# A change to a kernel

A Trainium2 kernel in Tile. Each change is traced through the code before it is run; then its result is given, and at the end why.

## The inputs

From the reference program:

~~~python
D_MODEL = 1024
BATCH = 1
SEQ = 256
DEPTH = 2
CTX_LEN = 256
GRID_W = 64
EPS = 1e-6
N_MOD = 6
HEAD_DIM = 64
ATTN_WIDTH = D_MODEL // 2
N_HEADS = ATTN_WIDTH // HEAD_DIM
N_KV_HEADS = 2
Q_PER_KV = N_HEADS // N_KV_HEADS
ROPE_THETA = 10000.0
ATTN_BLOCK = 128
SSD_WIDTH = D_MODEL - ATTN_WIDTH
SSD_HEAD_DIM = 64
SSD_HEADS = SSD_WIDTH // SSD_HEAD_DIM
SSD_GROUPS = 2
HEADS_PER_GROUP = SSD_HEADS // SSD_GROUPS
D_STATE = 128
CONV_WIDTH = 5
SSD_CHUNK = 128
D_FF = -(-8 * D_MODEL // (3 * 256)) * 256
Q_DIM = N_HEADS * HEAD_DIM
KV_DIM = N_KV_HEADS * HEAD_DIM
BC_DIM = SSD_GROUPS * D_STATE
XBC_DIM = SSD_WIDTH + 2 * BC_DIM
IN_DIM = Q_DIM + 2 * KV_DIM + SSD_WIDTH + XBC_DIM + SSD_HEADS
IN_SPLITS = (Q_DIM, Q_DIM + KV_DIM, Q_DIM + 2 * KV_DIM, Q_DIM + 2 * KV_DIM + SSD_WIDTH,
             Q_DIM + 2 * KV_DIM + SSD_WIDTH + XBC_DIM)
N_HEADS_2 = D_MODEL // HEAD_DIM
N_KV_HEADS_2 = 4
GROUP = N_HEADS_2 // N_KV_HEADS_2
RMS_EPS = 1e-6
NEG_INF = -1e30
def setup_inputs(seed=0):
    out = dict(first_inputs(seed))
    for name, value in second_inputs(seed + 1).items():
        if name != "x":
            out[name + "_2"] = value
    return out
def setup_inputs(seed=0):
    import zlib
    import numpy as np
    out = dict(_drawn_inputs(seed))
    spreads = {}
    factors = {'q_norm': 8.0,
     'k_norm': 8.0,
     'conv_b': 3.399,
     'd_skip': 2.742,
     'attn_gain_2': 3.714,
     'b_ada_2': 3.697,
     'kv_gain_2': 8.0,
     'b_kv_ada_2': 8.0,
     'cmp_pe_k_2': 5.642}
    for name, (base, spread) in spreads.items():
        noise = np.random.default_rng([zlib.crc32(name.encode()), seed]).standard_normal(out[name].shape)
        drawn = base * np.exp(spread * noise) if base else spread * noise
        out[name] = jnp.asarray(drawn.astype(out[name].dtype))
    for name, factor in factors.items():
        out[name] = (out[name] * factor).astype(out[name].dtype)
    return out
~~~

## The kernel

This version passes the check below. Parts that the changes do not touch are left out, as marked.

~~~python
import inspect
from contextlib import ExitStack, contextmanager
import numpy as np
import concourse.bass as bass
import concourse.tile as tile
from concourse import mybir
from concourse._compat import with_exitstack
F32 = mybir.dt.float32
F32R = mybir.dt.float32r
BF16 = mybir.dt.bfloat16
I32 = mybir.dt.int32
AF = mybir.ActivationFunctionType
ALU = mybir.AluOpType
AX = mybir.AxisListType
D = 1024
# ... lines 16 to 25 left out
C_ID, C_UF, C_UB, C_MF, C_MB = 0, 128, 256, 384, 512
# ... lines 27 to 43 left out
def shape_constants():
# ... lines 45 to 53 left out
    for t in range(2):
        tok = t * 128 + p
        ang = np.concatenate([(tok // 64)[:, None].astype(np.float32) * freqs,
                              (tok % 64)[:, None].astype(np.float32) * freqs], axis=1).astype(np.float64)
# ... lines 58 to 74 left out
class Prog:
# ... lines 76 to 99 left out
    def wk(self, *shape):
        n = int(np.prod(shape))
        t = self.wkp.tile([128, 520], F32, name="wk")[:, :n]
        if len(shape) == 1:
            return t
        names = "abc"[:len(shape)]
        return t.rearrange(f"p ({' '.join(names)}) -> p {' '.join(names)}", **dict(zip(names, shape)))
# ... lines 107 to 153 left out
    def setup(self):
# ... lines 155 to 158 left out
        self.ident = cons[:, C_ID:C_ID + 128]
        self.identr = self.cp.tile([128, 128], F32R, name="identr")
        nc.scalar.copy(self.identr, self.ident)
        self.ones = self.cp.tile([128, 128], F32, name="ones")
        nc.vector.memset(self.ones, 1.0)
# ... lines 164 to 171 left out
        for g in range(4):
            rows = self.wk(128)
            n = min(128, VEC_N - g * 128)
            nc.scalar.dma_start(rows[:n], a["vec"][g * 128:g * 128 + n])
            nc.tensor.transpose(pt[:, g * 128:g * 128 + n], rows[:n], self.ident[:n, :n])
# ... lines 177 to 192 left out
        for st, j, name in ((self.st1, 0, "c"), (self.st1, 1, "c_ctx"), (self.st2, 0, "c_2")):
            x = self.column(name)
            th = self.sm.tile([128, 8], F32, name="th")
            nc.scalar.activation(th, x, AF.Tanh, scale=0.5)
            nc.vector.tensor_scalar(th, th, 0.5, 0.5, op0=ALU.mult, op1=ALU.add)
# ... lines 198 to 216 left out
    def matvec_pe(self, w, c0, st, nd, dest, bname, boff):
# ... lines 218 to 229 left out
        for b in range(4):
            nc.tensor.transpose(pt[:, b * 128:b * 128 + 128], sb[:, b * 128:b * 128 + 128], self.ident)
# ... lines 232 to 238 left out
    def matvec_dve(self, w, c0, st, nd, dest, bname, boff):
        nc = self.nc
        accs = [self.mvp.tile([128, UNIT], F32, name="mv", bufs=4) for _ in range(2)]
        for hf in range(3 - nd):
            for k in range(KD):
                raw = self.matvec_unit(w, c0 + hf * UNIT, k)
                for cnd in range(nd):
                    acc = accs[hf + cnd]
                    with self.tc.issue_after(self.hold.ins) if self.hold else ExitStack():
                        if k == 0:
                            nc.vector.tensor_scalar(acc, raw, st[:, k, cnd:cnd + 1], None, op0=ALU.mult)
                        else:
                            nc.vector.scalar_tensor_tensor(acc, raw, st[:, k, cnd:cnd + 1], acc, op0=ALU.mult, op1=ALU.add)
                yield
        bank = self.bank("tr", 2)
        for g in range(4):
            nc.tensor.matmul(bank[32 * g:32 * g + 32, :], self.ones[:, 0:32], accs[g // 2][:, (g % 2) * 512:(g % 2) * 512 + 512],
# ... lines 256 to 259 left out
        for b in range(4):
            nc.tensor.transpose(pt[:, b * 128:b * 128 + 128], sb[:, b * 128:b * 128 + 128], self.ident)
# ... lines 262 to 268 left out
    def row_bcast(self, dst, col8):
        nc = self.nc
        for hf in range(2):
            b = self.bank()
            for k in range(4):
                kk = hf * 4 + k
                nc.tensor.matmul(b[:, k * 128:(k + 1) * 128], col8[:, kk:kk + 1].to_broadcast([128, 128]),
                                 self.ident, start=True, stop=True)
            self.evac(dst[:, hf * 512:hf * 512 + 512], b)
    def in_turn(self, name, op, after=None):
# ... lines 279 to 296 left out
    def unit(self, view, a, b, raw=None, after=None):
# ... lines 298 to 301 left out
        with self.tc.high_priority():
# ... lines 303 to 309 left out
            self.in_turn("hi", lambda: nc.scalar.copy(hl[:, 0], raw), after and after[0])
# ... lines 311 to 333 left out
    def rstd(self, ss, n, inv_n):
        nc = self.nc
        v, y, t = (self.small(name, n) for name in ("rs_v", "rs_y", "rs_t"))
        nc.vector.tensor_scalar(v, ss, inv_n, EPS, op0=ALU.mult, op1=ALU.add)
        nc.vector.tensor_scalar(t.bitcast(I32), v.bitcast(I32), 1, None, op0=ALU.logical_shift_right)
        nc.vector.tensor_scalar(y.bitcast(I32), t.bitcast(I32), -1.0, float(0x5F3759DF), op0=ALU.mult, op1=ALU.add)
        for _ in range(3):
            nc.vector.scalar_tensor_tensor(t, y, -0.5, y, op0=ALU.mult, op1=ALU.mult)
            nc.vector.tensor_mul(t, t, v)
            nc.vector.scalar_tensor_tensor(y, t, 1.5, y, op0=ALU.add, op1=ALU.mult)
# ... lines 344 to 348 left out
    def split_evac(self, hi, lo, src, scale=None, bias=None, keep=None):
# ... lines 350 to 354 left out
        if scale is None:
            nc.vector.tensor_copy(t, src)
        elif bias is None:
            nc.vector.tensor_scalar(t, src, scale, None, op0=ALU.mult)
        else:
            nc.vector.tensor_scalar(t, src, scale, bias, op0=ALU.mult, op1=ALU.add)
        nc.scalar.copy(hi, t)
        nc.vector.tensor_sub(lo, t, hi)
    def rs32(self, ss):
        v, r = self.sm.tile([128, 1], F32, name="rs_s", bufs=4), self.sm.tile([128, 1], F32, name="rs_r", bufs=4)
        self.nc.vector.scalar_tensor_tensor(v, ss[:, 0:1], D * EPS, ss[:, 1:2], op0=ALU.add, op1=ALU.add)
# ... lines 366 to 374 left out
    def prenorm(self, xs, dests):
# ... lines 376 to 380 left out
        for k0 in range(0, KD, per):
# ... lines 382 to 387 left out
            for A, sh, hT, col in dests:
                t = self.wk(per, n)
                for k in range(per):
                    kk = k0 + k
                    src = pt[:, k * n:k * n + n]
                    if k0 // per % 2:
                        nc.scalar.activation(t[:, k], src, AF.Identity, bias=sh[:, kk:kk + 1], scale=A[:, kk:kk + 1])
                    else:
                        nc.vector.tensor_scalar(t[:, k], src, A[:, kk:kk + 1], sh[:, kk:kk + 1], op0=ALU.mult, op1=ALU.add)
                hi, lo = (hT[:, i, k0:k0 + per, col:col + n] for i in range(2))
                nc.scalar.copy(hi, t)
                nc.vector.tensor_sub(lo, t, hi)
    def diagonal(self, x, r=None):
        d = self.sm.tile([128, 128], F32, name="diag", bufs=3)
        self.mark = self.nc.vector.tensor_scalar(d, self.ident, self.rs32(self.ssx[id(x)]) if r is None else r, 32.0,
                                                 op0=ALU.mult, op1=ALU.mult)
        return d
    def settle_pair(self, xs, srcs, row, post, w0):
# ... lines 406 to 410 left out
        def update(t, h):
            x = half(xs[t], h)
            if post:
                nc.vector.scalar_tensor_tensor(x, m[t, h], r[t], x, op0=ALU.mult, op1=ALU.add)
# ... lines 415 to 449 left out
    def settle(self, x, src, row, post):
# ... lines 451 to 460 left out
        if post:
            r = self.rs32(ss)
            for t, h in zip(m, self.halves(x)):
                nc.vector.scalar_tensor_tensor(h, t, r, h, op0=ALU.mult, op1=ALU.add)
# ... lines 465 to 471 left out
    def affine(self, w, sc):
        t = self.tiny("affine", 8)
        self.nc.vector.scalar_tensor_tensor(t, sc, 1.0, w, op0=ALU.add, op1=ALU.mult)
        return t
    def rope_tabs(self, dst, cos, sin, w=None, scale=1.0):
        nc = self.nc
        for h in range(2):
            nc.vector.tensor_scalar(dst[:, 0, h * 32:h * 32 + 32], cos, scale, None, op0=ALU.mult)
        nc.vector.tensor_scalar(dst[:, 1, 0:32], sin, -scale, None, op0=ALU.mult)
        nc.vector.tensor_scalar(dst[:, 1, 32:64], sin, scale, None, op0=ALU.mult)
# ... lines 482 to 485 left out
    def rope(self, dst, src, H, tab, out=None):
        nc = self.nc
        t2 = self.wk(8, 64)[:, :H]
        for h in range(2):
            nc.vector.tensor_mul(t2[:, :, h * 32:h * 32 + 32], src[:, :, 32 - h * 32:64 - h * 32],
                                 tab[:, 1, h * 32:h * 32 + 32].unsqueeze(1).to_broadcast([128, H, 32]))
        nc.vector.tensor_mul(dst, src, tab[:, 0].unsqueeze(1).to_broadcast([128, H, 64]))
# ... lines 493 to 495 left out
    def put_keys(self, pool, kS, d, H, t):
        nc = self.nc
        st = pool.tile([128, 2, H, 2, 64], F32R, name="kst")
        d2 = d.unsqueeze(2).to_broadcast([128, H, 2, 64])
        nc.scalar.copy(st[:, 0], d2)
        nc.vector.tensor_sub(st[:, 1], d2, st[:, 0])
        st = st.bitcast(F32)
        sl = slice(t * 128, t * 128 + 128)
        for i, copy in enumerate((nc.scalar.copy, nc.vector.tensor_copy)):
            p = self.bank("tr", 2)
            for h in range(H):
                nc.tensor.transpose(p[:, h * 128:h * 128 + 128], st[:, i, h].rearrange("p a d -> p (a d)"), self.ident)
            copy(kS[i][:, :, sl], p[:, :H * 128].rearrange("p (h n) -> p h n", h=H))
    def query_stack(self, pool, d, H):
        nc = self.nc
        qS = pool.tile([128, 8, 128], F32R, name="qS", bufs=2)[:, :H]
        for g in range(0, H, 4):
# ... lines 513 to 517 left out
            for h in range(4):
                nc.tensor.transpose(pt[:, h * 128:h * 128 + 128], st[:, h].rearrange("p a d -> p (a d)"), self.ident)
# ... lines 520 to 530 left out
    def attention_group(self, g, hb, nk, nkt, q_of, k_of, v_of, mask, o_of, sums):
        nc = self.nc
        st = {}
        def scores():
            sb = self.bank()
            if mask is not None:
                nc.tensor.matmul(sb[:, :hb * nk], self.identr, mask.unsqueeze(1).to_broadcast([128, hb, nk]),
# ... lines 538 to 544 left out
            nc.vector.tensor_reduce(nmx[:, :hb], sb[:, :hb * nk].rearrange("p (h k) -> p h k", h=hb), axis=AX.X,
# ... lines 546 to 548 left out
            for j in range(hb):
                nc.scalar.activation(pr[:, j * nk:(j + 1) * nk], sb[:, j * nk:(j + 1) * nk], AF.Exp,
                                     bias=nmx[:, j:j + 1], accum_out=sm[:, g + j:g + j + 1])
            st["pr"] = pr
        def turn():
            pr = st["pr"]
            tb = self.bank("tr", 2)
            for j in range(hb * nkt):
                nc.tensor.transpose(tb[:, j * 128:j * 128 + 128], pr[:, j * 128:j * 128 + 128], self.ident)
# ... lines 558 to 568 left out
    def to_mixT(self, mixT, k0, t, x, scale=None, diag=None):
        nc = self.nc
        pt = self.bank("tr", 2)
        for j in range(4):
            if diag is None:
                nc.tensor.transpose(pt[:, j * 128:j * 128 + 128], x[:, j * 128:j * 128 + 128], self.ident)
# ... lines 575 to 577 left out
        if scale is None:
            nc.vector.tensor_copy(f, pt)
        else:
            nc.vector.tensor_mul(f.rearrange("p (k n) -> p k n", k=4), pt.rearrange("p (k n) -> p k n", k=4),
                                 scale.unsqueeze(2).to_broadcast([128, 4, 128]))
        f = f.rearrange("p (k n) -> p k n", k=4)
        hi = mixT[:, 0, k0:k0 + 4, t * 128:t * 128 + 128]
        nc.scalar.copy(hi, f)
        nc.vector.tensor_sub(mixT[:, 1, k0:k0 + 4, t * 128:t * 128 + 128], f, hi)
    def block1_mixer(self, l, hT, mix_fill, scope):
# ... lines 588 to 602 left out
        with tc.tile_pool(name=f"mix{l}", bufs=1) as big:
# ... lines 604 to 618 left out
            def head_ss(t, src, h0, H):
                junk = self.wk(H * 64)
                nc.scalar.activation(junk, src, AF.Square)
                nc.vector.tensor_reduce(ss[:, t, h0:h0 + H], junk.rearrange("p (h d) -> p h d", d=64), axis=AX.X,
                                        op=ALU.add)
            kS = self.key_stacks(big, 2, 512)
            decay, sums = self.ssd_decay(l, big, dt_sb)
            def head_norm(t, src, h0, H, r, w, i):
                sv = src.rearrange("p (h d) -> p h d", d=64)
                nc.vector.tensor_mul(sv, sv, r.unsqueeze(2).to_broadcast([128, H, 64]))
                if t < 2:
                    self.rope(self.wk(8, 64)[:, :H], sv, H, tabs[:, t, i], sv)
                else:
                    nc.vector.tensor_mul(sv, sv, w.unsqueeze(1).to_broadcast([128, H, 64]))
                return sv
            def keys():
# ... lines 635 to 640 left out
                nc.vector.tensor_reduce(ss[:, :, 8:10], sq, axis=AX.X, op=ALU.add)
                r = self.rstd(ss[:, :, 8:10], (4, 2), 1.0 / 64)
                nc.vector.tensor_mul(kk, kk, r.unsqueeze(3).to_broadcast([128, 4, 2, 64]))
                t1, t2 = self.wk(2, 2, 64), self.wk(2, 2, 64)
                kl = kk[:, 0:2]
                for h in range(2):
                    sl = slice(32 * h, 32 * h + 32)
                    nc.vector.tensor_mul(t2[:, :, :, sl], kl[:, :, :, 32 - 32 * h:64 - 32 * h],
                                         tabs[:, :, 1, 1, sl].unsqueeze(2).to_broadcast([128, 2, 2, 32]))
                nc.vector.tensor_mul(t1, kl, tabs[:, :, 1, 0].unsqueeze(2).to_broadcast([128, 2, 2, 64]))
                nc.vector.tensor_add(kl, t1, t2)
                nc.vector.tensor_mul(kk[:, 2:4], kk[:, 2:4], kw.unsqueeze(1).unsqueeze(1).to_broadcast([128, 2, 2, 64]))
                for tp in range(2):
                    k2 = kk[:, 2 * tp:2 * tp + 2]
                    hi, lo = (self.wk(4, 2, 64).bitcast(F32R) for _ in range(2))
                    hv, lv = (x.rearrange("p (t h) c d -> p t h c d", t=2) for x in (hi, lo))
                    for t in range(2):
                        d2 = k2[:, t].unsqueeze(2).to_broadcast([128, 2, 2, 64])
# ... lines 659 to 661 left out
                    for j in range(4):
                        c = slice(128 * j, 128 * j + 128)
                        nc.tensor.transpose(pa[:, c], hi.bitcast(F32)[:, j].rearrange("p a d -> p (a d)"), self.ident)
                        nc.tensor.transpose(pb[:, c], lo.bitcast(F32)[:, j].rearrange("p a d -> p (a d)"), self.ident)
# ... lines 666 to 679 left out
            for t, b in zip(outs, self.lin_tok(xT, outs, a["w_z"][l], 512)):
                th = self.wk(512)
                nc.scalar.activation(th, b, AF.Tanh, scale=0.5)
                nc.vector.scalar_tensor_tensor(zs[:, t], th, 1.0, b, op0=ALU.add, op1=ALU.mult)
# ... lines 684 to 687 left out
            def conv_tile(f):
# ... lines 689 to 700 left out
                def conv():
                    pad, acc = st["pad"], self.wk(2, 256)
                    cw = lambda tap: self.column("conv_w", 40 * l + 8 * tap + f, 40 * l + 8 * tap + f + 1)
                    nc.scalar.activation(acc[:, :nseg], pad[:, :nseg, 0:256], AF.Identity, scale=cw(0),
                                         bias=self.column("conv_b", 8 * l + f, 8 * l + f + 1))
                    for tap in range(1, 5):
                        nc.vector.scalar_tensor_tensor(acc[:, :nseg], pad[:, :nseg, tap:tap + 256], cw(tap),
                                                       acc[:, :nseg], op0=ALU.mult, op1=ALU.add)
                    av = acc.rearrange("p s n -> p (s n)")[:, :n]
                    th = self.wk(512)
                    nc.scalar.activation(th[:, :n], av, AF.Tanh)
                    st["d"] = dst = av if f < 4 else (bT[:, f - 4] if f < 6 else cT[:, f - 6, :n])
                    nc.vector.scalar_tensor_tensor(dst, th[:, :n], 1.0, av, op0=ALU.add, op1=ALU.mult)
                def turn():
                    dst = st["d"]
                    pt = self.bank("tr", 2)
                    for t in tl:
                        nc.tensor.transpose(pt[:, t * 128:t * 128 + 128], dst[:, t * 128:t * 128 + 128], self.ident)
                    o = xs_tok[:, :, f * 128:f * 128 + 128] if f < 4 else b_tok[:, :, (f - 4) * 128:(f - 3) * 128]
                    self.evac(o, pt.rearrange("p (t n) -> p t n", t=4))
                return [project, conv, turn] if f < 6 else [project, conv]
            mixT = None
            stacks = {}
            def prep(t):
                if t in outs:
                    stacks[t] = self.query_stack(big, q_sb[t].rearrange("p (h d) -> p h d", d=64), 8)
            def att_tile(t):
                st = {}
                ks, kts = (slice(0, 512), tl) if t < 2 else (slice(256, 512), [2, 3])
                def get(name, make):
                    if name not in st:
                        st[name] = make()
                    return st[name]
                def norm():
                    rs = self.tiny("rsum", 8)
                    nc.vector.reciprocal(rs, st["sums"])
                    st["att"] = self.wk(512)
                    self.heads_out(st["att"], st["o"], rs)
                units = self.attention(
                    8, 128 * len(kts), lambda h: stacks[t][:, h],
                    lambda h: (kS[0][:, h // 4, ks], kS[1][:, h // 4, ks]),
                    lambda h, kt: kv[:, kts[kt], 128 + 64 * (h // 4):192 + 64 * (h // 4)],
                    None, lambda: get("o", lambda: self.bank("o", 2)), lambda: get("sums", lambda: self.tiny("sums", 8)),
                    [norm, lambda: to_mix(t, st["att"])])
                self.along(units, lambda: prep(t + 1), 3 if last else 4)
                return units
            def to_mix(t, x):
                nonlocal mixT
                if mixT is None:
                    mixT = self.split_cols()
                self.to_mixT(mixT, 0, t, x)
            sums()
            ssd = self.ssd(l, big, xs_tok, b_tok, bT, cT, outs)
            prep(outs[0])
            att = [att_tile(t) for t in outs]
            convs = [conv_tile(f) for f in (0, 1, 2, 3, 4, 6, 5, 7)]
            n_head = 7 if last else 5
            head, tail = att[0][:n_head], [u for x in att for u in x][n_head:]
            for u in tail:
                u.append(lambda: self.fill(mix_fill))
            if not last:
                ssd[0][1] = lambda f=ssd[0][1]: (f(), self.fill(1))
            self.pipeline(self.merge(head, convs) + self.merge(tail, ssd), (1, 2) if last else (1, 3))
        return mixT, outs, lambda: self.ssd_finish(l, zs, mixT, outs)
    def softplus(self, d, n):
        nc = self.nc
        t = [self.wk(n) for _ in range(4)]
        u, s, z, p = t
        nc.scalar.activation(u, d, AF.Abs)
        nc.scalar.activation(u, u, AF.Exp, scale=-1.0)
        nc.vector.tensor_scalar(s, u, 2.0, None, op0=ALU.add)
        nc.vector.reciprocal(s, s)
        nc.vector.tensor_mul(s, s, u)
        nc.vector.tensor_mul(z, s, s)
        nc.vector.tensor_scalar(p, z, 2.0 / 17, None, op0=ALU.mult)
        for k in (15, 13, 11, 9, 7, 5, 3, 1):
            nc.vector.scalar_tensor_tensor(p, p, 2.0 / k, s if k == 1 else z, op0=ALU.add, op1=ALU.mult)
        nc.vector.scalar_tensor_tensor(d, d, 0.0, p, op0=ALU.max, op1=ALU.add)
    def ssd_decay(self, l, big, dv):
        nc, cons = self.nc, self.cons
        bc = lambda ap, *shape: ap.to_broadcast(list(shape))
        tri = [cons[:, C_UF:C_UF + 128], cons[:, C_UB:C_UB + 128]]
        strict = [cons[:, C_MF:C_MF + 128], cons[:, C_MB:C_MB + 128]]
# ... lines 784 to 790 stand in the diff
                nc.vector.tensor_tensor(d[:, i], dv, bc(self.hvec("dt_bias_" + nm, l).unsqueeze(1), 128, 4, 8), op=ALU.add)
                nc.scalar.activation(A[:, 8 * i:8 * i + 8], self.hvec("a_log_" + nm, l), AF.Exp)
            self.softplus(d.rearrange("p a t h -> p (a t h)"), 64)
            for i in range(2):
                nc.vector.scalar_tensor_tensor(ad[:, i], d[:, i], -1.0, bc(A[:, 8 * i:8 * i + 8].unsqueeze(1), 128, 4, 8),
# ... lines 796 to 801 stand in the diff
                                     ad[:, i].rearrange("p t h -> p (t h)"), start=True, stop=True)
            nc.scalar.activation(ec.rearrange("p a b t h -> p (a b t h)"), cum[:, 0:192], AF.Exp)
# ... lines 804 to 810 stand in the diff
        cbm, xd, h = {}, {}, [None, None]
        def chunk_cb(t):
            b = self.bank()
            for g in range(2):
                nc.tensor.matmul(b[:, g * 128:g * 128 + 128], bT[:, g, t * 128:t * 128 + 128],
                                 cT[:, g, t * 128:t * 128 + 128], start=True, stop=True)
            m = big.tile([128, 2, 2, 128], F32, name="cbm", bufs=2)
            for i in range(2):
                nc.vector.tensor_mul(m[:, i], b[:, 0:256].rearrange("p (g n) -> p g n", g=2),
                                     bc(tri[i].unsqueeze(1), 128, 2, 128))
            cbm[t] = m
        def xdt(t, i):
            x = self.wk(8, 64)
            nc.vector.tensor_mul(x, heads(xs_tok[:, t]), bc(d[:, i, t].unsqueeze(2), 128, 8, 64))
            return x
# ... lines 826 to 836 stand in the diff
            def mask():
                if i == g == 0:
# ... lines 839 to 845 stand in the diff
                for j in range(4):
                    hh = 4 * g + j
                    nc.tensor.matmul(yb["b"][:, hh * 64:hh * 64 + 64], st["sx"][:, j], xd[t, i][:, hh],
                                     start=(i == 0 and hh == 0), stop=(i == 1), skip_group_check=True)
            return [decay, mask, product]
        def collect(t, yb):
            y = self.yp.tile([128, 512], F32, name="qy", bufs=4)
            nc.vector.tensor_mul(heads(y), heads(xs_tok[:, t]), bc(self.hvec("d_skip", l).unsqueeze(2), 128, 8, 64))
            nc.vector.tensor_add(y, y, yb["b"])
            ysum[t] = y
        def chain(i, t, first):
            st = {}
            def products():
                if t in outs and not first:
                    b = self.bank()
                    for g in range(2):
                        nc.tensor.matmul(b[:, g * 256:g * 256 + 256], cT[:, g, t * 128:t * 128 + 128],
                                         h[i][:, g * 256:g * 256 + 256], start=True, stop=True)
                    st["y"] = b
                if t == (1, 0)[i]:
                    return
                xe = self.wk(8, 64)
                de = self.tiny("de", 8)
                nc.vector.tensor_mul(de, ec[:, i, 1, t], d[:, i, t])
                nc.vector.tensor_mul(xe, heads(xs_tok[:, t]), bc(de.unsqueeze(2), 128, 8, 64))
                b = self.bank()
                for g in range(2):
                    nc.tensor.matmul(b[:, g * 256:g * 256 + 256], b_tok[:, t, g * 128:g * 128 + 128],
                                     xe[:, 4 * g:4 * g + 4].rearrange("p h d -> p (h d)"), start=True, stop=True)
                if first:
                    h[i] = big.tile([128, 512], F32, name=f"h{i}")
                    nc.scalar.copy(h[i], b)
                else:
                    st["h"] = b
            def update():
                if "y" in st:
                    yi = self.wk(8, 64)
                    nc.vector.tensor_mul(yi, heads(st["y"]), bc(ec[:, i, 0, t].unsqueeze(2), 128, 8, 64))
                    nc.vector.tensor_add(heads(ysum[t]), heads(ysum[t]), yi)
                if "h" in st:
                    nc.vector.tensor_mul(heads(h[i]), heads(h[i]), bc(ec[:, i, 2, t].unsqueeze(2), 128, 8, 64))
                    nc.vector.tensor_add(h[i], h[i], st["h"])
            return [products, update]
        units = []
        for t in outs:
            yb = {}
            for i in range(2):
                for g in range(2):
                    units.append(intra(t, i, g, yb))
            units[-1].append(lambda t=t, yb=yb: collect(t, yb))
        chains = [[2, 3, 0, 1], [3, 2, 1, 0]]
        for step in range(4):
            for i in range(2):
                units.append(chain(i, chains[i][step], step == 0))
        return units
    def ssd_finish(self, l, zs, mixT, outs):
        nc, ysum = self.nc, self.ysum
        nw = self.column("ssd_norm", 4 * l, 4 * l + 4)
        for pair in ([2, 3], [0, 1]):
            pair = [t for t in pair if t in outs]
            if not pair:
                continue
            ss, r = (self.sm.tile([128, 2], F32, name=n, bufs=2) for n in ("ssy", "rsy"))
            for i, t in enumerate(pair):
                y = ysum[t]
                nc.vector.scalar_tensor_tensor(y, y, 0.5, zs[:, t], op0=ALU.mult, op1=ALU.mult)
                self.sumsq(ss[:, i:i + 1], y)
            nc.vector.tensor_scalar(ss, ss, 1.0 / 512, EPS, op0=ALU.mult, op1=ALU.add)
            nc.gpsimd.tensor_tensor(r, ss, self.mhalf2[:, :2], op=ALU.pow)
            for i, t in enumerate(pair):
                diag = self.wk(128)
                nc.vector.tensor_scalar(diag, self.ident, r[:, i:i + 1], None, op0=ALU.mult)
                self.to_mixT(mixT, 4, t, ysum[t], nw, diag)
    def lin_wide(self, xT, groups, w, kt, after, fill=0, between=None):
        for gi, tiles in enumerate(groups):
            banks = [[self.bank("o", 2) if gi and not i else self.bank() for _ in range(2)] for i in range(len(tiles))]
            def mul(i, k, u):
                for hf in range(2):
                    self.mm3(banks[i][hf], xT(k, tiles[i]), (u[0][:, hf], u[1][:, hf]), k == 0, k == kt - 1)
            unit = lambda k: self.unit(w[k * 128:(k + 1) * 128, :], 2, 512)
# ... lines 926 to 940 left out
    def out_proj(self, xT, groups, w, xs, rows, post, nxt, between=None, w0=None):
        def after(tiles, banks):
            if len(groups) == 1:
                nxt(None)
                self.settle_pair(xs[:2], banks, rows[0], post, w0)
            else:
                for t, b in zip(tiles, banks):
                    self.settle(xs[t], b, rows[t // 2], post)
            nxt(tiles)
        self.lin_wide(xT, groups, w, KD, after, 0, between)
    def gate_rows(self, pool, mod, j, w, conds):
        rows = []
        for c in range(conds):
# ... lines 954 to 960 left out
            rows.append(row)
        return rows
    def ffn(self, name, xs, hT, w_gate, w_up, w_down, row_fn, post, fills, order, nxt, need=(), w0=None):
# ... lines 964 to 967 left out
        with tc.tile_pool(name=name, bufs=1) as big:
            part = [big.tile([128, D], F32, name=f"m{t}") for t in tiles] if n == 512 else None
            na = 8192 // (2 * n)
            for hi, (f0, f1) in enumerate(halves):
# ... lines 972 to 996 left out
                lead = 3 if hi == 0 and len(order) > 1 else 0
# ... lines 998 to 1009 left out
                if hi == len(halves) - 1:
                    self.drain(*need)
                    rows = row_fn(big)
                if hi < len(halves) - 1:
# ... lines 1014 to 1018 left out
                def after(pair, banks):
                    if part is None:
                        nxt(None)
                        self.settle_pair(xs, banks, rows[0], post, w0)
                        nxt(pair)
                        return
                    for t, b in zip(pair, banks):
# ... lines 1026 to 1029 left out
                        self.settle(xs[t], b, rows[t // 2], post)
                    nxt(pair)
                self.lin_wide(gk, [p for p in ([0, 1], [2, 3]) if p[0] < len(xs)], w_down[1][f0 * 128:f1 * 128], nf, after, fills[-1])
    def positions_tables(self):
# ... lines 1034 to 1040 left out
        nc.tensor.transpose(pt[:, 0:2], pf, self.ident[0:2, 0:2])
# ... lines 1042 to 1049 left out
        for parts in ((c1, c2, c3, float(2 * np.pi - c1 - c2 - c3)), (c1, float(2 * np.pi - c1))):
            nc.vector.tensor_scalar(n, ang, float(1.0 / (2 * np.pi)), None, op0=ALU.mult)
            nc.vector.tensor_scalar(n, n, 12582912.0, None, op0=ALU.add)
            nc.vector.tensor_scalar(n, n, 12582912.0, None, op0=ALU.subtract)
            for c in parts:
                nc.vector.scalar_tensor_tensor(ang, n, -c, ang, op0=ALU.mult, op1=ALU.add)
# ... lines 1056 to 1058 left out
        nc.scalar.activation(cs, n, AF.Sin, bias=self.half_pi, scale=-1.0)
        for t in range(2):
            self.rope_tabs(self.tab2[:, t, 0], cs[:, t], sn[:, t], scale=0.125)
            self.rope_tabs(self.tab2[:, t, 1], cs[:, t], sn[:, t])
    def heads_out(self, dst, o_bank, coef, add=None):
        nc = self.nc
        ov = o_bank.rearrange("p (h d) -> p h d", d=64)
        cv = coef.unsqueeze(2).to_broadcast([128, 8, 64])
        if add is None:
# ... lines 1068 to 1072 left out
    def masks2(self):
        self.causr = self.cp.tile([128, 256], F32R, name="causr")
        self.nc.scalar.activation(self.causr[:, 0:128], self.ident, AF.Copy, scale=0.0)
# ... lines 1076 to 1078 left out
    def dsa(self, hT):
# ... lines 1080 to 1083 left out
        with tc.tile_pool(name="dsa", bufs=1) as big:
# ... lines 1085 to 1097 left out
            with tc.tile_pool(name="dsa_i", bufs=1) as bi:
# ... lines 1099 to 1109 left out
                def index(t):
# ... lines 1111 to 1115 left out
                    for g in range(0, 8, hb):
# ... lines 1117 to 1123 left out
                        nc.scalar.activation(rel, sb, AF.Relu)
# ... lines 1125 to 1149 left out
                for t in tl:
                    wd.append(bi.tile([128, 8, 128], F32, name=f"wd{t}"))
                    for h in range(8):
                        nc.scalar.activation(wd[t][:, h], self.ident, AF.Copy, scale=ik[:, t, 64 + h:65 + h])
# ... lines 1154 to 1174 left out
    def att_job(self, mixT, t, hf, q_of, prep, branches, first=None):
        nc = self.nc
        nk = 128 * (t + 1)
        st = {}
# ... lines 1179 to 1181 left out
        for b, (kS, v_of, mask, coef) in enumerate(branches):
# ... lines 1183 to 1186 left out
            def norm(b=b, coef=coef):
# ... lines 1188 to 1191 left out
                add = "att" in st
                if not add:
                    st["att"] = self.wk(512)
                self.heads_out(st["att"], st["o", b], rs, add=add or None)
# ... lines 1196 to 1202 left out
    def compress(self, big, which, src):
        nc, a = self.nc, self.a
        st = {}
        def blocks():
            xT2 = big.tile([128, 4, 256], F32, name="cmp_xT")
            for t in range(2):
                dd = self.wk(4, 2, 64)
                nc.vector.tensor_copy(dd, src[:, t].rearrange("p (h d) -> p h d", d=64).unsqueeze(2).to_broadcast([128, 4, 2, 64]))
                pt = self.bank("tr", 2)
                for h in range(4):
                    nc.tensor.transpose(pt[:, h * 128:h * 128 + 128], dd[:, h].rearrange("p a d -> p (a d)"), self.ident)
# ... lines 1214 to 1221 left out
            for i in range(0, 16, 8):
                f = self.wk(8, 4, 15)
                x = xT2[:, :, 2 * i:2 * i + 240].rearrange("p h (n j) -> p j h n", j=16)[:, ::2]
                nc.vector.tensor_add(f, x, pe[:, i:i + 8].unsqueeze(2).unsqueeze(3).to_broadcast([128, 8, 4, 15]))
                nc.scalar.copy(xsv[:, 0, i:i + 8, :, 0:15], f)
                nc.vector.tensor_sub(xsv[:, 1, i:i + 8, :, 0:15], f, xsv[:, 0, i:i + 8, :, 0:15])
        def hidden():
# ... lines 1229 to 1239 left out
            nc.vector.tensor_scalar(u, u, 0.044715, 1.0, op0=ALU.mult, op1=ALU.add)
            nc.vector.tensor_mul(u, u, x)
            nc.scalar.activation(u, u, AF.Tanh, scale=float(np.sqrt(2 / np.pi)))
            nc.vector.scalar_tensor_tensor(x, u, 1.0, x, op0=ALU.add, op1=ALU.mult)
        def columns():
            x = st["x"]
            pt = self.bank("tr", 2)
            for j in range(2):
                nc.tensor.transpose(pt[:, j * 64:j * 64 + 64], x[:, j * 128:j * 128 + 128], self.ident[0:64, 0:64])
# ... lines 1249 to 1252 left out
    def nsa(self, hT, ahead):
# ... lines 1254 to 1258 left out
        with tc.tile_pool(name="nsa", bufs=1) as big:
# ... lines 1260 to 1276 left out
            def queries(w, n, H, ng):
                wd = ng + 64 * H
                for t, b in zip(tl, self.lin_tok(xT, tl, w, wd)):
                    if ng:
                        nc.scalar.activation(gt[:, t], b[:, 0:48], AF.Tanh, scale=0.5)
# ... lines 1282 to 1291 left out
            def compressed_values():
                for j in range(2):
                    nc.vector.tensor_copy(hr[:, j], hv[:, j].unsqueeze(2).to_broadcast([128, 4, 8, 16]))
# ... lines 1295 to 1299 left out
                for h in range(4):
                    blk = cons[:, C_BLK + 4 * (h % 2):C_BLK + 4 * (h % 2) + 4].unsqueeze(2).to_broadcast([128, 4, 64])
                    nc.vector.tensor_mul(
                        vbd[:, h // 2, 256 * (h % 2):256 * (h % 2) + 256].rearrange("p (a d) -> p a d", a=4),
                        b[:, h * 64:h * 64 + 64].unsqueeze(1).to_broadcast([128, 4, 64]), blk)
# ... lines 1305 to 1327 left out
            with tc.tile_pool(name="nsaq", bufs=1) as bq:
# ... lines 1329 to 1334 left out
                def job(n, t, hf):
                    gv = gt[:, t, 24 * hf:24 * hf + 24].rearrange("p (h b) -> p b h", b=3)
                    def coef(i):
                        def f(c):
                            nc.vector.scalar_tensor_tensor(c, gv[:, i], 1.0, c, op0=ALU.add, op1=ALU.mult)
# ... lines 1340 to 1345 left out
                    def compressed(st):
                        def scores():
                            qS = stacks[n]
                            sb = self.bank()
                            nc.tensor.matmul(sb[:, 0:128], self.identr,
                                             self.cmpr[:, 16 * t:16 * t + 16].unsqueeze(1).to_broadcast([128, 8, 16]),
# ... lines 1352 to 1359 left out
                            nc.vector.tensor_reduce(mx, sv, axis=AX.X, op=ALU.max)
                            pr = self.wk(8, 16)
                            nc.vector.tensor_tensor(pr, sv, mx.unsqueeze(2).to_broadcast([128, 8, 16]), op=ALU.subtract)
                            nc.scalar.activation(pr, pr, AF.Exp)
                            st["cs"] = self.tiny("csums", 8)
                            nc.vector.tensor_reduce(st["cs"], pr, axis=AX.X, op=ALU.add)
                            st["pr"] = pr
                        def turn():
                            tb = self.bank("tr", 2)
                            nc.tensor.transpose(tb[:, 0:128], st["pr"].rearrange("p h n -> p (h n)"), self.ident)
# ... lines 1370 to 1411 left out
    def moe_mixer(self, entry):
# ... lines 1413 to 1416 left out
        with ExitStack() as pools:
            big = iota = wr = rows = A = sh = bias = Ar = sel = gate = pos = cnt = cnti = None
            def ahead():
                nonlocal big, iota, wr, rows, A, sh, bias, Ar, sel, gate, pos, cnt, cnti
                big = pools.enter_context(tc.tile_pool(name="moe", bufs=1, side="right"))
# ... lines 1422 to 1434 left out
                nc.vector.tensor_mul(wr, wr, A.unsqueeze(2).to_broadcast([128, 8, NE]))
                yield
                rows = big.tile([128, D], F32, name="row_a")
                self.row_bcast(rows, mod[:, 0, 16:24])
                yield
                Ar = self.halves(big.tile([128, D], F32, name="row_b"))
                for hf in range(2):
                    b = self.bank("tr", 2)
                    for k in range(4):
                        kk = hf * 4 + k
                        nc.tensor.matmul(b[:, k * 128:(k + 1) * 128], A[:, kk:kk + 1].to_broadcast([128, 128]),
                                         self.ident, start=True, stop=True)
# ... lines 1447 to 1466 left out
            def finish(tiles, banks):
                rk, lgb = self.bank("o", 2), self.bank()
                rs, tp, m8s, exs, ins = {}, {}, {}, {}, {}
                def columns(t, hf):
                    tp[t, hf] = self.bank("tr", 2)
                    for k in range(4):
                        c = (4 * hf + k) * 128
                        nc.tensor.transpose(tp[t, hf][:, k * 128:k * 128 + 128], xs[t][:, c:c + 128], self.ident)
# ... lines 1475 to 1489 left out
                def choose(t):
                    lg, m8, mr = self.tiny("lg", NE), self.tiny("m8", 8), self.tiny("mr", NE)
                    nc.vector.scalar_tensor_tensor(lg, lgb[:, t * 8:t * 8 + NE], rs[t], bias, op0=ALU.mult, op1=ALU.add)
# ... lines 1493 to 1497 left out
                def place_(t):
                    if t:
                        nc.tensor.matmul(rk[:, 8:16], self.ones, sel[:, 0], start=True, stop=False)
                    nc.tensor.matmul(rk[:, 8 * t:8 * t + 8], before, sel[:, t], start=(t == 0), stop=True)
                    nc.vector.tensor_scalar(pos[:, t], sel[:, t], -10000.0, 10000.0, op0=ALU.mult, op1=ALU.add)
# ... lines 1503 to 1505 left out
                def weights(t):
# ... lines 1507 to 1509 left out
                    nc.scalar.activation(ex, lg, AF.Exp, bias=nm)
                    ins["act"] = nc.scalar.activation(z, m8[:, 1:2], AF.Exp, bias=nm)
                    nc.vector.tensor_scalar(z, z, 1.0, None, op0=ALU.add)
# ... lines 1513 to 1516 left out
                with self.in_order():
                    self.settle(xs[0], banks[0], rows, False)
# ... lines 1519 to 1523 left out
                    self.settle(xs[1], banks[1], rows, False)
# ... lines 1525 to 1547 left out
                for t in tiles:
                    nc.tensor.matmul(rk[:, 16:24], self.ones, sel[:, t], start=(t == 0), stop=(t == 1))
                nc.vector.tensor_reduce(cnt, rk[:, 16:24], axis=AX.X, op=ALU.max)
# ... lines 1551 to 1564 left out
            def expert(e, s0):
                pick = lambda tile_: lambda k: (tile_[:, 0, k], tile_[:, 1, k])
# ... lines 1567 to 1571 left out
                def gather():
# ... lines 1573 to 1577 left out
                    for t in tl:
                        nc.tensor.transpose(tb[:, t * 128:t * 128 + 128], oh[:, t].bitcast(F32), self.ident)
# ... lines 1580 to 1582 left out
                    for g in range(2):
# ... lines 1584 to 1592 left out
                        nc.vector.tensor_add(f, b.rearrange("p (k n) -> p k n", k=4),
                                             sh[:, 4 * g:4 * g + 4].unsqueeze(2).to_broadcast([128, 4, 128]))
# ... lines 1595 to 1610 left out
                def turn(c):
                    hh = st.pop(c)
                    tb = self.bank("tr", 2)
                    for j in range(4):
                        nc.tensor.transpose(tb[:, j * 128:j * 128 + 128], hh[:, j * 128:j * 128 + 128], self.ident)
# ... lines 1616 to 1635 left out
                def scatter():
                    for t in tl:
                        for i in range(2):
# ... lines 1639 to 1642 left out
                            nc.vector.scalar_tensor_tensor(x, b, gate[:, t, e:e + 1], x, op0=ALU.mult, op1=ALU.add)
# ... lines 1644 to 1694 left out
        st = {}
# ... lines 1696 to 1705 left out
    def block2(self, entry):
# ... lines 1707 to 1712 left out
        nxt, st = self.entry(xs, conds)
        with tc.tile_pool(name="op2", bufs=1) as op:
            rows = self.gate_rows(op, mod, 2, None, 1)
            self.out_proj(mx, [[0, 1]], a["a_w_out_2"][0], xs, rows, False, nxt, None, (a["ffn_w_gate_2"][0][0], 8, 128))
# ... lines 1717 to 1724 left out
    def block1(self):
# ... lines 1726 to 1753 left out
        for l in range(2):
            mod = mods[l]
            last = l == 1
            nco = 1 if last else 2
            scope = ExitStack()
            mixT, outs, finish = self.block1_mixer(l, entry["hT"], 0.3 if l else 0.9, scope)
            self.drain(*(second if last else first[2:3]))
            self.settle_fillers()
            mx = lambda k, t: (mixT[:, 0, k, t * 128:t * 128 + 128], mixT[:, 1, k, t * 128:t * 128 + 128])
            order = [[0, 1]] if last else [[2, 3], [0, 1]]
            nxt, st = ffn_entry(l, nco, () if last else first[3:5])
            def between():
                finish()
                scope.close()
            with tc.tile_pool(name=f"op{l}", bufs=1) as op:
                rows = self.gate_rows(op, mod, 2, self.column("norm_mix_post", 8 * l, 8 * l + 8), nco)
                self.out_proj(mx, order, a["w_out"][l], xs, rows, True, nxt, between, (a["w_gate"][l][0], 8, 128))
            if last:
                md = self.mod_a[0]
                conds = lambda: [[(self.affine(self.column("attn_gain_2", 0, 8), md[:, 0, 8:16]), md[:, 0, 0:8], 0)]]
                nxt, entry = self.entry(xs, conds, self.ada[0])
            else:
                nxt, entry = mix_entry(1, second[:2])
            row_fn = lambda pool: self.gate_rows(pool, mod, 5, self.column("norm_ffn_post", 8 * l, 8 * l + 8), nco)
            self.ffn(f"ffn{l}", xs[:len(outs)], st["hT"], a["w_gate"][l], a["w_up"][l], (a["w_down_first"], a["w_down"][l]), row_fn, True,
                     (1.7, 0) if last else (4, 1, 0), order, nxt, () if last else first[5:], (a["w_ik"][0], 2, 328))
        return entry
@with_exitstack
def tile_kernel(ctx, tc, a, out):
    p = Prog(ctx, tc, a, out)
    p.setup()
    p.x = [p.cp.tile([128, D], F32, name=f"x{i}") for i in range(2)]
    for i in range(2):
        p.nc.scalar.dma_start(p.x[i], a["x"][0, i * 128:(i + 1) * 128])
    p.positions_tables()
    p.masks2()
    with tc.tile_pool(name="h", bufs=4) as p.hp:
        with tc.tile_pool(name="mv", bufs=1) as p.mvp:
            with tc.tile_pool(name="xc", bufs=1) as xcp:
                p.xc = [xcp.tile([128, D], F32, name=f"xc{i}") for i in range(2)]
                for i in range(2):
                    p.nc.scalar.dma_start(p.xc[i], a["ctx"][0, i * 128:(i + 1) * 128])
                entry = p.block1()
            entry = p.block2(entry)
        p.moe_mixer(entry)
def host_arrays(inputs):
    d = {k: np.ascontiguousarray(v) for k, v in inputs.items()}
    vec = np.concatenate([d.pop(n).reshape(-1, 128) for n, _ in VEC], axis=0)
    heads = np.concatenate([d.pop(n).reshape(-1) for n, _ in HEADS])
    d["vec"] = np.ascontiguousarray(vec)
    d["heads"] = np.ascontiguousarray(heads)
    d["router"] = np.ascontiguousarray(d.pop("moe_w_router_2").reshape(8, 128, NE).transpose(1, 0, 2))
    cat = lambda w, *cols: np.ascontiguousarray(np.concatenate([w[..., a:b] for a, b in cols], axis=-1))
    def units(w, n, kn):
        *lead, K, N = w.shape
        i = len(lead)
        w = w.reshape(*lead, K // (128 * kn), kn, 128, N // n, n)
        w = w.transpose(*range(i), i + 3, i, i + 2, i + 1, i + 4)
        return np.ascontiguousarray(w.reshape(*lead, N // n, K // (128 * kn), 128, kn * n))
    w = d.pop("w_in")
    d["w_q"], d["w_z"] = units(w[..., 0:512], 512, 2)[:, 0], units(w[..., 768:1280], 512, 2)[:, 0]
    d["w_conv"] = units(w[..., 1280:2304], 128, 8)[:, :, 0]
    d["w_kvdt"] = units(cat(w, (512, 768), (2304, 2312)), 264, 2)[:, 0]
    for name in ("w_gate", "w_up", "ffn_w_gate_2", "ffn_w_up_2"):
        d[name] = units(d[name], 128, 8)[:, :, 0]
    d["w_down_first"] = units(d["w_down"][0, :11 * 128], 512, 1)
    w = d.pop("a_w_in_2")[0]
    d["w_ik"] = units(cat(w, (2048, 2120), (1024, 1280)), 328, 2)[0]
    d["w_iq"], d["w_dsa_v"] = units(w[:, 1536:2048], 512, 2)[0], units(w[:, 1280:1536], 256, 4)[0]
    d["w_dsa_q"] = units(w[:, 0:1024], 512, 2)
    w = d.pop("b_w_q_2")[0]
    d["w_nsa_g"], d["w_nsa_q"] = units(cat(w, (1024, 1072), (0, 256)), 304, 2)[0], units(w[:, 256:1024], 384, 2)
    d["w_kv_2"] = units(d["w_kv_2"], 512, 2)
    for name in ("cmp_w1_k_2", "cmp_w1_v_2"):
        d[name] = units(d[name], 256, 4)[0]
    for name in ("moe_w_gate_2", "moe_w_up_2"):
        d[name] = units(d[name][0], 512, 2)
    d["cons"] = shape_constants()
    return d
def kernel(**inputs):
    import concourse.bacc as _bacc
# ... lines 1835 to 1841 stand in the diff
        aps[name] = nc.dram_tensor(f"in_{name}_dram", a.shape, mybir.dt.from_np(a.dtype), kind="ExternalInput").ap()
    out = nc.dram_tensor("out_0_dram", (256, D), F32, kind="ExternalOutput").ap()
    with _tile.TileContext(nc) as tc:
        tile_kernel(tc, aps, out)
    r = _run(nc, [feed], core_ids=[0])
    return r.results[0]["out_0_dram"].reshape(1, 256, D)
~~~

## The check

Each version is built for the chip and then run in the instruction-level simulator with its race detector on. The run must end, and the outputs must be finite and agree with the reference within bounds. A version can fail by a data race, a semaphore race, a deadlock, NaN or inf, wrong values, a read of memory that it has not written, or a refusal by the build. The simulator fills memory that was never written with NaN and refuses most reads of bytes that still belong to an earlier tile. Tile gives a tile its slot at its first write; tiles of one tag take their slots in the order in which the code first writes them, while other ready work may be reordered; a deadlock over slots is found when the kernel is built.

## Change 1, to the kernel above

~~~diff
--- before.py
+++ after.py
@@ -784,7 +784,9 @@
         d = big.tile([128, 2, 4, 8], F32, name="d")
         ad = big.tile([128, 2, 4, 8], F32, name="ad")
         ec = big.tile([128, 2, 3, 4, 8], F32, name="ec")
-        self.decay_tiles = tri, strict, d, ad, ec
+        stat, mov = (big.tile([128, 2, 128], F32R, name=n) for n in ("seg_s", "seg_m"))
+        pick = big.tile([128, 32], F32, name="seg_p")
+        self.decay_tiles = tri, strict, d, ad, ec, (stat, mov, pick)
         def steps():
             A = self.tiny("A", 16)
             for i, nm in enumerate(("fwd", "bwd")):
@@ -796,6 +798,22 @@
                                                op0=ALU.mult, op1=ALU.mult)
         def sums():
             cum = self.bank("o", 2)
+            ad4 = self.wk(2, 4, 32)
+            for i in range(2):
+                nc.gpsimd.tensor_copy(ad4[:, i], bc(ad[:, i].rearrange("p t h -> p (t h)").unsqueeze(1), 128, 4, 32))
+                nc.tensor.matmul(cum[:, 256 + 128 * i:384 + 128 * i], ad4[:, i].rearrange("p k c -> p (k c)"), tri[i],
+                                 start=True, stop=True)
+            rows = cum[:, 256:512].rearrange("p (i n) -> p i n", i=2)
+            hi = self.wk(2, 128).bitcast(F32R)
+            one = bc(self.ones[:].unsqueeze(1), 128, 2, 128)
+            nc.scalar.copy(hi, rows)
+            nc.scalar.copy(mov[0:32], hi[0:32])
+            nc.vector.tensor_sub(mov[32:64], rows[32:64], hi[32:64])
+            nc.scalar.copy(mov[64:128], one[64:128])
+            nc.scalar.copy(stat[0:64], one[0:64])
+            nc.scalar.activation(stat[64:96], hi[64:96], AF.Copy, scale=-1.0)
+            nc.vector.tensor_sub(stat[96:128], hi[96:128], rows[96:128])
+            nc.vector.tensor_reduce(pick, self.ident.rearrange("p (k c) -> p c k", k=4), axis=AX.X, op=ALU.add)
             for i in range(2):
                 for j, m in enumerate((tri[i], strict[i], self.ones)):
                     nc.tensor.matmul(cum[:, (i * 3 + j) * 32:(i * 3 + j + 1) * 32], m,
@@ -804,7 +822,7 @@
         return steps, sums
     def ssd(self, l, big, xs_tok, b_tok, bT, cT, outs):
         nc = self.nc
-        tri, strict, d, ad, ec = self.decay_tiles
+        tri, strict, d, ad, ec, (stat, mov, pick) = self.decay_tiles
         bc = lambda ap, *shape: ap.to_broadcast(list(shape))
         heads = lambda ap: ap.rearrange("p (h d) -> p h d", d=64)
         self.ysum = ysum = {}
@@ -826,11 +844,11 @@
         def intra(t, i, g, yb):
             st = {}
             def decay():
-                sr = self.wk(4, 128)
-                nc.gpsimd.tensor_mul(sr, bc(ad[:, i, t, 4 * g:4 * g + 4].unsqueeze(2), 128, 4, 128),
-                                     bc(tri[i].unsqueeze(1), 128, 4, 128))
+                sr = self.wk(4, 128).bitcast(F32R)
+                nc.gpsimd.tensor_mul(sr, bc(mov[:, i].bitcast(F32).unsqueeze(1), 128, 4, 128),
+                                     bc(pick[:, 8 * t + 4 * g:8 * t + 4 * g + 4].unsqueeze(2), 128, 4, 128))
                 b = self.bank()
-                nc.tensor.matmul(b, strict[i], sr.rearrange("p h n -> p (h n)"), start=True, stop=True)
+                nc.tensor.matmul(b, stat[:, i], sr.rearrange("p h n -> p (h n)"), start=True, stop=True)
                 sx = self.wk(4, 128)
                 nc.scalar.activation(sx.rearrange("p h n -> p (h n)"), b, AF.Exp)
                 st["sx"] = sx
@@ -839,7 +857,8 @@
                     chunk_cb(t)
                 if g == 0:
                     xd[t, i] = xdt(t, i)
-                nc.vector.tensor_mul(st["sx"], st["sx"], bc(cbm[t][:, i, g].unsqueeze(1), 128, 4, 128))
+                nc.vector.scalar_tensor_tensor(st["sx"], st["sx"], 1.0, bc(cbm[t][:, i, g].unsqueeze(1), 128, 4, 128),
+                                               op0=ALU.min, op1=ALU.mult)
             def product():
                 if "b" not in yb:
                     yb["b"] = self.bank("o", 2)
@@ -1835,7 +1854,7 @@
     import concourse.tile as _tile
     from concourse.bass_utils import run_bass_kernel_spmd as _run
     arrays = host_arrays(inputs)
-    nc = _bacc.Bacc("TRN2", target_bir_lowering=False, num_devices=1)
+    nc = _bacc.Bacc("TRN2", target_bir_lowering=False, num_devices=1, dynamic_dma_scratch_size=1024)
     aps, feed = {}, {}
     for name, a in arrays.items():
         feed[f"in_{name}_dram"] = a
~~~

### Trace

1. Hunks in order.
- Hunk 1 adds pool `big` tiles `seg_s`, `seg_m` ([128,2,128] F32R) and `seg_p` ([128,32] F32).
- Hunk 2, in `sums()`, adds two `wk` tiles (`ad4`, `hi`), two gpsimd copies, two matmuls into `cum[:, 256:512]`, partition-sliced writes of `mov` and `stat`, and a reduce into `pick`.
- Hunk 3 unpacks the new tuple.
- Hunk 4, in `decay()`, makes `sr` an F32R view, fed from `mov` and `pick`. The stationary operand becomes `stat[:, i]`.
- Hunk 5 clamps `sx` to 1.0 before the `cbm` product.
- Hunk 6 sets `dynamic_dma_scratch_size=1024`.

2. Space. Growth is 1024 + 1024 + 128 = 2176 bytes per partition. The Trainium skill, "SBUF — State Buffer", gives the descriptor scratch as 16 KiB, so hunk 6 frees space if the argument counts bytes. The total cannot be formed. The printed DMAs are on `nc.scalar` and use no software ring. The other DMA lines are left out.

3. Do the new groups in `cum` damage the old ones? New outputs are columns 256:384 (i=0) and 384:512 (i=1). Old outputs are `(i*3+j)*32`, columns 0 to 192. Every matmul has `start=True, stop=True`, so none accumulates. A start clears bits and leaves the data. Column 512 is the end of the 2 KiB bank. The bank is read by ScalarE (`copy(hi, rows)`) and VectorE (two `tensor_sub`), then written by TensorE. All accesses go through the one tile `cum`, and Tile orders same-bank pairs of different engines. Closed.

4. What `rows` holds. `ad4[s, i, k, c] = ad[s, i, c]` with c = 8t+h, 256 floats in a 520-wide `wk` tile. The matmul gives out[m, n] = sum over s of `ad4[s, m]`·`tri[i][s, n]`, with m = 32k + c. So each of the four quadrants holds the same running sum S_c[n]. Both operands are plain F32 in SBUF, and the gpsimd copies touch no PSUM. `ad` is written by `steps()` and was already read in `sums()`, so its first reading function is unchanged.

5. Coverage of `mov` and `stat`. `mov` is written on 0:32 (hi), 32:64 (rows − hi) and 64:128 (ones). `stat` is written on 0:64 (ones), 64:96 (−hi) and 96:128 (hi − rows). All 128 partitions and both i are covered. Start partitions are 0, 32, 64 and 96, with 32-partition spans at 32 and 96. Each `tensor_sub` has one PSUM and one SBUF input on the same partitions, which is legal. All writers precede `ssd = self.ssd(...)`, since `sums()` is called first.

6. `pick[p, c]` = sum over k of `ident[p, 32k+c]`, which is 1 where p mod 32 = c. The slice `8t+4g : 8t+4g+4` runs 0:4 at (t=0, g=0), 12:16 at (1,1) and 28:32 at (3,1), inside 32 columns and matching c = 8t+h.

7. New decay product. `sr[p, j, n] = mov[p, i, n]·pick[p, c_j]`. Only the four partitions c, 32+c, 64+c and 96+c survive. Then b[m, j, n] = 1·hi[n] + 1·lo[n] − hi[m]·1 − lo[m]·1 = S_c[n] − S_c[m]. The old form was the sum over s of `strict[s, m]`·ad[s]·`tri[s, n]`. The lines that build these masks are left out. If `strict` is the complement of `tri`, the old form is S[n] − S[m] inside the kept triangle and 0 outside it. On that reading the kept region agrees. The hi/lo split preserves precision, and the products with 0 and 1 are exact.

8. Is the F32R output of gpsimd legal? `sr` is an F32R view written by `nc.gpsimd.tensor_mul` in SBUF, and both matmul operands are F32R. Printed F32R producers so far are ScalarE and VectorE. The Trainium skill does not say whether GpSimd may write this dtype, so a refusal here stays possible but is not shown. The `wk(...).bitcast(F32R)` form already stands in `keys()`.

9. The region outside the triangle. `ad = d·(−1)·A` with d from softplus (d ≥ 0) and A = exp(a_log) > 0, so ad ≤ 0 and S falls along the scan direction. Where n precedes m, S[n] − S[m] is positive and equals the sum of |ad| over the segment, up to 127 tokens. The old code fed 0 to the exponential there. The new code feeds the positive value to `nc.scalar.activation(sx..., b, AF.Exp)` with no clamp in front. Float32 exp overflows above about 88.7, so an inf appears once the mean |ad| of one head exceeds 88.7/127 ≈ 0.70 per token.

10. Is that mean reached? `d` before softplus is a projection of normed activations plus `dt_bias`. The draws of `a_log`, `dt_bias` and `w_in` are not printed. For a raw value of unit spread and small bias, softplus averages about 0.8, so A near 1 already gives about 100. With a bias near −3 and unit spread, d averages about 0.08, and A above 9 overflows. With a bias near −5, d is about 0.01 and nothing overflows. There are 8 heads × 2 directions × 2 layers, with up to 4 chunks each, and one fast head suffices. The added clamp shows that values above 1 do occur. Overflow in at least one head is more likely than not, but it depends on the data.

11. Does the clamp remove it? `mask()` computes `min(sx, 1.0)` then multiplies by `cbm`, which is 0 outside the triangle through `tri[i]`. min(inf, 1) = 1 and 1·0 = 0, so the final values are finite and correct. The inf is nevertheless written to the `wk` tile `sx` by the activation and read as an input by the VectorE instruction in the next stage. That is an inf on the way, met at the first `intra` unit holding a fast head. Inside the triangle the exact value is at most 1, so the clamp only trims rounding.

12. Slots and neighbours. `sums()` takes two more `wk` slots. `ad4` is released after its two matmuls and `hi` after the last `tensor_sub`, and both depend only on `ad`, `cum` and constants. The `wk` buffer count is left out. `decay()` still takes two `wk` tiles and one bank, so the pipeline's slot pattern is the same. On gpsimd the copies and the later `tensor_mul` share no tile. No cycle is visible.

13. Forecast. The algebra, coverage and bank ordering close. Two risks remain. A build refusal over the gpsimd F32R write or the smaller scratch would be met first, but no printed line shows it. The unclamped exponential of step 9 follows from printed lines and needs only one head with segment sum above 88.7. It is the most likely failure, as an inf in `sx`. If decays are small throughout, or the transient inf is tolerated, the version passes, with `min(sx, 1.0)` closing the riskiest access.

Verdict before the run: it produces NaN or inf (chance of passing: 40 in 100).

### Result

The version produced NaN or inf.

~~~text
NonfiniteError: dt.float32@mm_1532_set:[[512, 128], [1, 512]]_acted has 3717 nonfinite elements, 5.67169189453125%
~~~

## Trying a fix

Step 9 found this. The message's [[512, 128], [1, 512]] fits the bank `b` in `decay()`, and `_acted` its `AF.Exp`; 3717 of 65536 elements is the printed 5.67%. The repair must cap the exponent at 0 before `AF.Exp`; the `min` in `mask()` is too late.

~~~diff
--- before.py
+++ after.py
@@ -851,5 +851,6 @@
                 nc.tensor.matmul(b, stat[:, i], sr.rearrange("p h n -> p (h n)"), start=True, stop=True)
                 sx = self.wk(4, 128)
-                nc.scalar.activation(sx.rearrange("p h n -> p (h n)"), b, AF.Exp)
+                nc.vector.tensor_scalar(sx.rearrange("p h n -> p (h n)"), b, 0.0, None, op0=ALU.min)
+                nc.scalar.activation(sx, sx, AF.Exp)
                 st["sx"] = sx
             def mask():
~~~

With every exponent at most 0, the exponential stays near or below 1, while kept entries change only where rounding had made them positive. `sx` keeps its one `wk` slot and the bank count is unchanged; the new VectorE step is ordered by Tile. The remaining risk is an error in the split sums or the left-out masks that the inf had hidden, or a race met later in the run. Passing is likely. Chance of passing: 87 in 100.

The patched version passed the check.

The run confirms that capping before `AF.Exp` cures the fault for the check; the patched version was not run on a chip. No part of the change is given up, and one VectorE instruction is added. "must cap the exponent at 0" is too strong: with the later `min` kept, a positive cap below about 88.7 would also keep the result finite. That `min` now only trims rounding and could go.

## Why change 1 failed

The deciding rule comes from the message: a nonfinite activation result stops the run, even if a later instruction would discard it. By the code, `min` would turn the inf into 1 and the zero of `cbm` would then give 0. Before the change, `strict[i]` and `tri[i]` summed only `ad` terms, all at most 0, so the exponent was never positive, whatever the left-out mask builders hold, provided their entries are not negative.

On a chip. Only the checker objects to this; by the code and the pages no harm to the result on a chip follows (not run).

The trace in hindsight. Steps 9 and 11 decided the case: the first found the uncapped positive argument, the second noted that the inf is written before the `min`. Step 10 rested on guessed draws of `a_log` and `dt_bias`; the run settled that the overflow is reached, and step 13's case of a tolerated transient inf did not occur.

Step 7 rested on left-out mask lines; the patched version keeps the same product and agrees with the reference, which supports that reading. The refusal weighed in step 8 over the gpsimd F32R write, and the smaller scratch of step 2, did not stop the patched version, which keeps both. Step 12's left-out `wk` count produced no deadlock.

To carry over. When a masked sum that feeds `AF.Exp` is replaced by a difference of cumulative sums, check the sign and size of the exponent in the region masked afterwards. If the exponential overflows, a clamp placed after it comes too late: the inf is already written to the tile, and the simulator rejects it.
